# A change to a kernel

A Trainium2 kernel in Tile for eight cores. Each change is traced through the code before it is run; then its result is given, and at the end why.

## The inputs

From the reference program:

~~~python
D_MODEL = 1024
BATCH = 1
SEQ = 512
DEPTH = 1
CHUNK = 64
MIX_WIDTH = D_MODEL
LRU_WIDTH = MIX_WIDTH // 2
ATT_WIDTH = MIX_WIDTH - LRU_WIDTH
LRU_BLOCKS = 8
LRU_BLOCK_W = LRU_WIDTH // LRU_BLOCKS
CONV_W = 4
LRU_C = 8.0
ATT_HEADS = 8
ATT_HEAD_DIM = ATT_WIDTH // ATT_HEADS
Q_BLOCK = 128
D_FF = -(-8 * D_MODEL // (3 * 256)) * 256
IN_COLS = 2 * LRU_WIDTH + 3 * ATT_WIDTH
EPS = 1e-6
CONV_WIDTH = D_MODEL // 2
CONV_GROUPS = 8
CONV_K = 3
ATTN_HEADS = 8
HEAD_DIM = 64
ATTN_WIDTH = ATTN_HEADS * HEAD_DIM
N_BRANCH = 2
FFN_HIDDEN = 2816
FFN_CONV_K = 3
IN_SPLITS = (CONV_WIDTH, CONV_WIDTH, CONV_WIDTH, ATTN_WIDTH, ATTN_WIDTH, ATTN_WIDTH, ATTN_HEADS, N_BRANCH * D_MODEL)
IN_WIDTH = sum(IN_SPLITS)
_drawn_inputs = setup_float32
def setup_float32(seed=0):
    out = dict(first_inputs(seed))
    for name, value in second_inputs(seed + 1).items():
        if name != "x":
            out[name + "_2"] = value
    return out
def setup_float32(seed=0):
    import zlib
    import numpy as np
    out = dict(_drawn_inputs(seed))
    spreads = {}
    factors = {'b_rg': 8.0,
     'b_ig': 8.0,
     'norm_mix_g_2': 2.859,
     'b_gate_2': 8.0,
     'norm_ffn_g_2': 12.461,
     'norm_f_g_2': 7.704}
    for name, (base, spread) in spreads.items():
        noise = np.random.default_rng([zlib.crc32(name.encode()), seed]).standard_normal(out[name].shape)
        drawn = base * np.exp(spread * noise) if base else spread * noise
        out[name] = __import__('jax').numpy.asarray(drawn.astype(out[name].dtype))
    for name, factor in factors.items():
        out[name] = (out[name] * factor).astype(out[name].dtype)
    return out
def setup_inputs():
    return {k: jnp.asarray(v).astype(jnp.bfloat16) for k, v in setup_float32(0).items()}
~~~

## The kernel

This version passes the check below. Parts that the changes do not touch are left out, as marked.

~~~python
import concourse.bass as bass
from concourse import mybir
AF = mybir.ActivationFunctionType
OP = mybir.AluOpType
AX = mybir.AxisListType
BF = mybir.dt.bfloat16
F32 = mybir.dt.float32
GROUPS = [list(range(8))]
EPS = 1e-6
def input_shard_spec():
    return {"x": (None, ("core_a", "core_b", "hbm"), None)}
def kernel(tc, ins, outs):
    nc = tc.nc
    with tc.sbuf_pool(name="sb", bufs=1) as sb, tc.sbuf_pool(name="wk", bufs=2) as wk, \
            tc.psum_pool(name="pp", bufs=7) as pp, tc.psum_pool(name="pw", bufs=1) as pw:
        Kernel(tc, nc, ins, outs[0], sb, wk, pp, pw).run()
class Kernel:
    def __init__(self, tc, nc, ins, out, sb, wk, pp, pw):
        self.tc, self.nc, self.ins, self.out = tc, nc, ins, out
        self.sb, self.wk, self.pp, self.pw = sb, wk, pp, pw
        self.nwarm = 0
    def ps(self, name):
        return self.pp.tile([128, 512], F32, name=name, tag="ps")
    def warm(self, n, rhs=None):
        rhs = self.pt[:] if rhs is None else rhs
        cols = 1
        for d in rhs.shape[1:]:
            cols *= d
        p = self.pw.tile([128, 512], F32, name=f"warm{self.nwarm}", tag="warm")
        self.nwarm += 1
        for _ in range(n):
# ... lines 32 to 38 stand in the diff
        return self.wk.tile(shape, dt, name=name, tag=tag)
    def consts(self):
        nc = self.nc
        g = nc.gpsimd
        self.ident = self.t([128, 128], BF, "ident")
        g.memset(self.ident[:], 0.0)
        g.affine_select(out=self.ident[:], in_=self.ident[:], pattern=[[-1, 128]], compare_op=OP.not_equal,
                        fill=1.0, base=0, channel_multiplier=1)
        self.ones = self.t([128, 128], BF, "ones")
        g.memset(self.ones[:], 1.0 / 1024)
# ... lines 49 to 80 left out
    def loads(self):
        nc, ins = self.nc, self.ins
        S = nc.sync
        self.xin = self.t([64, 1024], BF, "xin")
        S.dma_start(out=self.xin[:], in_=ins["x"][0])
        self.voff = {}
        va = self.t([8, 128], BF, "va")
# ... lines 88 to 133 stand in the diff
            self.tc.add_manual_dep(d.ins, after.ins.name,
                                   mybir.DependencyInfo(mybir.DependencyClass.Sync, mybir.DependencyReason.DATA),
                                   reason="pace")
        return d
    def build_stream(self):
# ... lines 139 to 144 stand in the diff
            def get():
                if name not in W:
                    W[name] = self.t(shape, BF, name, tag=tag or name)
                return W[name]
# ... lines 149 to 172 stand in the diff
        g = tile("w2", [128, 8, 5, 64])
        gv = tile("wvf", [128, 8, 65])
        for i, b in enumerate((0, 3, 1, 4)):
            add(lambda g=g, i=i: g()[:, :, i, :], w[:, :, bass.ds(pid * 64 + b * 512, 64)])
        add(lambda: gv()[:, :, 0:64], w[:, :, bass.ds(pid * 64 + 5 * 512, 64)])
        add(lambda: gv()[:, :, 64:65], w[:, :, bass.ds(pid + 3072, 1)])
        add(lambda g=g: g()[:, :, 4, :], w[:, :, bass.ds(pid * 64 + 2 * 512, 64)])
        g = tile("w2g", [128, 8, 256])
        add(lambda g=g: g()[:, 0:4], w[:, 0:4, bass.ds(pid * 256 + 3080, 256)])
        add(lambda g=g: g()[:, 4:8], w[:, 4:8, bass.ds(pid * 256 + 3080, 256)])
# ... lines 183 to 190 stand in the diff
        nc = self.nc
        p = self.ps("vpa")
        nc.tensor.matmul(p[:, 0:8], self.va[:], self.ident[0:8, 0:8], start=True, stop=True)
        self.vta = self.t([128, 8], F32, "vta")
        nc.vector.tensor_copy(self.vta[:], p[:, 0:8])
    def vec_l(self):
        nc = self.nc
        p = self.ps("vpl")
        for h in range(2):
# ... lines 200 to 224 stand in the diff
        return ap.unsqueeze(2).to_broadcast([128, 8, 64])
    def bc_t(self, ap):
        return ap.unsqueeze(1).to_broadcast([128, 8, 64])
    def small(self, name):
        return self.w([128, 64], F32, name, "small")
    def rsqrt(self, p, out, name):
        nc = self.nc
        n = p.shape[0]
        l = self.small(name + "l")[0:n, 0:p.shape[1]]
        nc.scalar.activation(l, p, AF.Ln, bias=self.epst[0:n, 0:1])
        nc.scalar.activation(out, l, AF.Exp, scale=-0.5)
    def norm(self, x3, g, ones, name):
        nc = self.nc
        sq = [self.w([128, 4, 64], BF, f"{name}sq{i}", f"sq{i}") for i in range(2)]
        nc.scalar.activation(sq[0][:], x3[:, 0:4, :], AF.Square)
        nc.vector.tensor_tensor(sq[1][:], x3[:, 4:8, :], x3[:, 4:8, :], op=OP.mult)
        p = self.ps(name + "ms")
# ... lines 242 to 248 stand in the diff
        hs = []
        for i in range(4):
            h = self.w([128, 2, 64], BF, f"{name}h{i}", f"h{i}")
            nc.vector.tensor_tensor(h[:], xg[:, 2 * i:2 * i + 2, :], r[:].unsqueeze(1).to_broadcast([128, 2, 64]),
                                    op=OP.mult)
            hs.append(h)
        return hs
    def residual(self, xo, xn, po, g, name, scale=None):
        nc = self.nc
        hs, sq = [], []
        for i in range(2):
            h4 = slice(4 * i, 4 * i + 4)
            if scale is None:
                nc.vector.tensor_tensor(xn[:, h4], xo[:, h4], po[i], op=OP.add)
            else:
                nc.vector.scalar_tensor_tensor(xn[:, h4], po[i], scale, xo[:, h4], op0=OP.mult, op1=OP.add)
            for q in (2 * i, 2 * i + 1):
                h = self.w([128, 2, 64], BF, f"{name}h{q}", f"h{q}")
                nc.vector.tensor_tensor(h[:], xn[:, 2 * q:2 * q + 2],
                                        g[:, 2 * q:2 * q + 2].unsqueeze(2).to_broadcast([128, 2, 64]), op=OP.mult)
                hs.append(h)
# ... lines 270 to 280 left out
    def gather(self, hs, name, buf, r=None):
# ... lines 282 to 285 left out
        R = None
        if r is not None:
            R = self.t([128, 8, r.shape[1]], F32, f"{name}R", tag="R")
            pairs.append((R[:], r[:]))
        self.sends(pairs, repeat="R p f -> S p R f")
        return (lambda k: hall[k // kq][:, :, (k % kq) * 64:(k % kq) * 64 + 64]), R
    def sends(self, pairs, **kw):
        outs = [o for o, _ in pairs]
        with self.tc.collective(replica_groups=GROUPS, shared_outs=outs, sems=len(pairs)) as cc:
            incs = [cc.remote_dma_broadcast_einops(o, i, remote_sem=cc.sems[n], **kw) for n, (o, i) in enumerate(pairs)]
            for n, (o, _) in enumerate(pairs):
                cc.wait_inc(cc.sems[n], incs[n], acquire=[o])
# ... lines 298 to 301 left out
    def proj(self, p, hk, lhs, ks, M=128):
        for k in ks:
            mm = self.nc.tensor.matmul(p[0:M, :], lhs(k), hk(k), start=(k == 0), stop=(k == 7))
        return mm
    def tok_proj(self, pv3, hk, w, ks):
        for k in ks:
            for tt in range(4):
                for h in range(2):
                    mm = self.nc.tensor.matmul(pv3[h * 64:h * 64 + 64, tt, :], hk(k)[:, 2 * tt + h, :], w(k),
                                               start=(tt == 0 and k == 0), stop=(tt == 3 and k == 7))
        return mm
    def out_proj(self, w, ks, name):
        p = [self.ps(f"{name}{i}")[:, 0:256].rearrange("p (m t) -> p m t", m=4) for i in range(2)]
        n = len(ks)
        for h in range(2):
            for i, mv in enumerate(ks):
                for m in range(4):
                    mm = self.nc.tensor.matmul(p[h][:, m, :], w(i, 4 * h + m), mv, start=(i == 0 and m == 0),
                                               stop=(i == n - 1 and m == 3))
        return p, mm
# ... lines 322 to 327 left out
    def body(self):
        nc = self.nc
        self.loads()
        self.build_stream()
# ... lines 332 to 338 stand in the diff
        A.activation(jk[0][:], self.xin[:, 0:512], AF.Square, accum_out=s2[:, 0:1])
        V.scalar_tensor_tensor(jk[1][:], self.xin[:, 512:1024], 1.0, self.xin[:, 512:1024], op0=OP.mult, op1=OP.mult,
                               accum_out=s2[:, 1:2])
# ... lines 342 to 352 stand in the diff
            for k in range(4):
                for part in range(2):
                    nc.tensor.matmul(p3[:, k, :], self.xin[:, (4 * hf + k) * 128:(4 * hf + k + 1) * 128], dr[:, part, :],
                                     start=(k == 0 and part == 0), stop=(k == 3 and part == 1))
            for q in range(2):
                h = self.w([128, 2, 64], BF, f"n0h{2 * hf + q}", f"h{2 * hf + q}")
                k0 = 4 * hf + 2 * q
                V.tensor_tensor(h[:], p3[:, 2 * q:2 * q + 2],
# ... lines 361 to 366 stand in the diff
        xT = self.t([128, 8, 64], F32, "xT")
        self.vec_l()
        self.lru_params()
        A.copy(xT[:], px3)
        self.acts("exp_and_others")
        self.warm(5, self.wide(hs))
        y = self.mix1(hk)
# ... lines 374 to 380 stand in the diff
        x1 = self.t([128, 8, 64], F32, "x1")
        hs, sq = self.residual(xT, x1, po, self.v("norm_ffn", 8), "n1")
        p = self.ps("n1ms")
        self.warm(2)
        self.mean(p[:, 0:64], lambda k: self.ones[:], sq)
        r = self.small("n1r")
# ... lines 387 to 398 stand in the diff
        p = self.ps("n4ms")
        self.warm(2)
        self.mean(p[:, 0:64], lambda k: self.ones[:], sq)
        r = self.small("n4r")
# ... lines 403 to 410 stand in the diff
        self.finish(hs, sq)
    def wide(self, hs):
        return hs[0][:].unsqueeze(1).to_broadcast([128, 4, 2, 64])
    def double_norm(self, x2, hs, sq):
        nc = self.nc
        A, V, G = nc.scalar, nc.vector, nc.gpsimd
        p1, p2, p3 = self.ps("n2ms"), self.ps("n3ms"), self.ps("n3mt")
        self.warm(2)
        self.mean(p1[:, 0:64], lambda k: self.ones[:], sq)
        self.mean(p2[:, 0:64], lambda k: self.onesg[:, k, :], sq)
        for k in range(8):
            nc.tensor.matmul(p3[0:64, 0:1], sq[k // 4][:, k % 4, :], self.ones[:, 0:1], start=(k == 0), stop=False)
            nc.tensor.matmul(p3[0:64, 1:2], sq[k // 4][:, k % 4, :], self.onesg[:, k, 0:1], start=False, stop=(k == 7))
# ... lines 424 to 428 left out
        G.memset(rr[64:128, 64:65], 0.0)
        w = ((slice(0, 128), slice(0, 64), p1[:, 0:64], p2[:, 0:64]),
             (slice(0, 64), slice(64, 65), p3[0:64, 0:1], p3[0:64, 1:2]))
        for a, b, m1, m2 in w:
            A.activation(l[a, b], m1, AF.Ln, bias=self.epst[a, 0:1])
        for a, b, m1, m2 in w:
            A.activation(q[a, b], l[a, b], AF.Exp, scale=-1.0)
            V.tensor_tensor(t[a, b], m2, q[a, b], op=OP.mult)
        for a, b, m1, m2 in w:
            A.activation(t[a, b], t[a, b], AF.Ln, bias=self.epst[a, 0:1])
            V.tensor_tensor(t[a, b], t[a, b], l[a, b], op=OP.add)
        for a, b, m1, m2 in w:
            A.activation(rr[a, b], t[a, b], AF.Exp, scale=-0.5)
        A.activation(r1[:], l[:, 0:64], AF.Exp, scale=-0.5)
        hk, R = self.gather(hs, "hall2", 0, rr)
        x3 = self.t([128, 8, 64], F32, "x3", tag="xT")
        G.tensor_tensor(x3[:], x2[:], self.bc_k(self.v("norm_final", 8)), op=OP.mult)
        G.tensor_tensor(x3[:], x3[:], self.bc_t(r1[:]), op=OP.mult)
        return hk, R, x3
    def finish(self, hs, sq):
        nc = self.nc
        ob = self.t([64, 2, 8, 512], BF, "oall", tag="wo")
        oall = [ob[:, i] for i in range(2)]
        osb = [self.t([64, 512], BF, f"osb{i}") for i in range(2)]
        pf = [self.ps(f"pf{i}") for i in range(2)]
        pm = self.ps("n5ms")
        def flip(i):
            for k in range(4):
                nc.tensor.matmul(pf[i][0:64, k * 128:(k + 1) * 128], hs[2 * i + k // 2][:, k % 2, :], self.ident[:],
                                 start=(k == 0), stop=(k == 3))
        flip(0)
        self.mean_t(pm[0:64, 0:1], sq)
        flip(1)
        r = self.t([64, 1], F32, "r5")
        self.rsqrt(pm[0:64, 0:1], r[:], "n5")
        nc.vector.tensor_scalar(osb[0][:], pf[0][0:64, :], r[:, 0:1], None, op0=OP.mult)
        nc.scalar.activation(osb[1][:], pf[1][0:64, :], AF.Copy, scale=r[:, 0:1])
        self.sends([(oall[i], osb[i][:]) for i in range(2)], repeat="R p f -> S p R f")
        for i in range(2):
            nc.sync.dma_start(out=self.out[0].rearrange("(r p) f -> p r f", p=64)[:, :, i * 512:(i + 1) * 512], in_=oall[i])
    def mix1(self, hk):
        nc, ins, wi = self.nc, self.ins, self.wi
        V, A = nc.vector, nc.scalar
        LO, HI = range(4), range(4, 8)
        dg = self.t([64, 4, 2, 64], BF, "dg")
        for i in range(4):
            V.tensor_scalar(dg[:, i], self.ident[0:64, 0:64].unsqueeze(1).to_broadcast([64, 2, 64]),
                            self.vtl[0:64, i:i + 1], None, op0=OP.mult)
# ... lines 477 to 515 stand in the diff
        where = {0: ("z0", 0), 1: ("z1", 0), 2: ("z2", 0), 3: ("z1", 384)}
        zv = {j: Z[n][:, o:o + 512 - 128 * j] for j, (n, o) in where.items()}
        for j, st, sp_ in ((1, True, False), (3, False, True), (2, True, True), (0, True, True)):
# ... lines 519 to 528 stand in the diff
        for n in ("z1", "z2", "z0"):
            o, w = part[n]
            V.tensor_scalar(na[:, o:o + w], Z[n][:, 0:w], 30.0, None, op0=OP.min)
        vS = self.t([128, 4, 64], BF, "vS")
# ... lines 533 to 539 stand in the diff
        V.tensor_tensor(tri[64:128, :], gi, lg, op=OP.mult)
# ... lines 541 to 547 stand in the diff
        V.tensor_copy(vS[:], pv3)
        V.scalar_tensor_tensor(gi, tg, 1.0, lg, op0=OP.add, op1=OP.mult)
        for n in ("z1", "z2", "z0"):
            o, w = part[n]
            V.tensor_tensor(sp[:, o:o + w], Z[n][:, 0:w], na[:, o:o + w], op=OP.max)
            V.tensor_tensor(sp[:, o:o + 128], sp[:, o:o + 128], self.mask01[:], op=OP.mult)
            if n == "z1":
                V.tensor_tensor(sp[:, 384:512], sp[:, 384:512], self.mask01[:], op=OP.mult)
        A.activation(a2[:], a2[:], AF.Ln, bias=self.tiny[0:64, 0:1])
        A.activation(a2[:], a2[:], AF.Exp, scale=0.5)
        spv = {1: sp[:, 0:384], 3: sp[:, 384:512], 2: sp[:, 512:768], 0: sp[:, 768:1280]}
        at = self.t([128, 1280], BF, "at")
        atv = {1: at[:, 0:384], 3: at[:, 384:512], 2: at[:, 512:768], 0: at[:, 768:1280]}
        Sb = {n: self.ps("s" + n) for n in ("z1", "z2", "z0")}
        zv = {j: Sb[n][:, o:o + 512 - 128 * j] for j, (n, o) in where.items()}
        for j, st in ((1, True), (3, False), (2, True), (0, True)):
            nc.tensor.matmul(zv[j], kT[64:128, j * 128:(j + 1) * 128], qT[64:128, j * 128:512], start=st, stop=False)
        def suffix(j, stop):
            n = 512 - 128 * j
            nc.tensor.matmul(zv[j][:, 0:128], self.ident[:], self.kmask[:], start=False, stop=False)
# ... lines 568 to 586 left out
        A.copy(y[64:128, :], pya[64:128, :])
        return y
    def lru_params(self):
# ... lines 590 to 593 left out
        nc.scalar.activation(sv[:, 0:1], sv[:, 1:2], AF.Exp)
        nc.scalar.activation(sv[:, 0:1], sv[:, 0:1], AF.Ln, bias=1.0)
# ... lines 596 to 599 left out
    def ffn(self, hk, R, wname, oname, name, conv, p_in, p_out):
        nc = self.nc
        wi = self.W[wname]
        A, V = nc.scalar, nc.vector
        W = [128, 128, 96]
        G, U = {}, {}
        ras = []
# ... lines 607 to 634 stand in the diff
        p_in = list(p_in)
        for q in range(4):
            mm = self.proj(G[0], hk, lhs(0, 0), range(2 * q, 2 * q + 2), W[0])
            if q == 0:
                self.pump(mm, p_in.pop(0))
            mm = self.proj(U[0], hk, lhs(1, 0), range(2 * q, 2 * q + 2), W[0])
        self.pump(mm, p_in.pop(0))
        for j in (1, 2):
# ... lines 643 to 660 stand in the diff
                finish(j, g, u)
        self.acts("natural_log_exp_and_others")
        po = [self.ps(f"{name}po{h}")[:, 0:256].rearrange("p (m t) -> p m t", m=4) for h in range(2)]
        for j in range(3):
            n, wo = W[j], self.W[f"{oname}{j}"]
            for h in range(2):
                for r in range(8):
                    for m in range(4):
                        mm = nc.tensor.matmul(po[h][:, m, :], wo[0:n, r, (4 * h + m) * 128:(4 * h + m + 1) * 128],
                                              ras[j][0:n, r, :], start=(j == 0 and r == 0 and m == 0),
                                              stop=(j == 2 and r == 7 and m == 3))
                self.pump(mm, (p_out[j] + 1 - h) // 2)
        return po
    def mix2(self, hk, R):
        nc, W, w2 = self.nc, self.W, self.W["w2"]
        V, A, G = nc.vector, nc.scalar, nc.gpsimd
        wvf = W["wvf"]
        s8 = lambda ap: ap.rearrange("p (s t) -> p s t", s=8)
        RT = R[:, :, 0:64]
        rt = self.t([128, 4], F32, "rt")
        pv, pA, pB, pC = self.ps("pv2"), self.ps("p2A"), self.ps("p2B"), self.ps("p2C")
        pv3 = pv[:, 0:260].rearrange("p (t d) -> p t d", t=4)
        lV = lambda k: wvf[:, k, :]
        lA, lB, lC = (lambda k: w2[:, k, 0:2, :]), (lambda k: w2[:, k, 2:4, :]), (lambda k: w2[:, k, 4, :])
        for q in range(4):
# ... lines 686 to 698 stand in the diff
        for h in range(2):
            hs = slice(64 * h, 64 * h + 64)
            V.tensor_copy(rt[hs, :], R[0:64, :, 64].rearrange("p (t h) -> p t h", h=2)[:, :, h])
        V.tensor_tensor(s8(kT[64:128, :]), s8(pB[64:128, :]), RT[64:128], op=OP.mult)
        V.scalar_tensor_tensor(s8(qT[64:128, :]), s8(pA[64:128, :]), 0.125, RT[64:128], op0=OP.mult, op1=OP.mult)
        cbs, ccs = self.t([64, 512], F32, "cbs", tag="hl"), self.t([64, 512], F32, "ccs", tag="a2")
        A.copy(ccs[:], pB[0:64, :])
        A.copy(cbs[:], pA[0:64, :])
        G.tensor_tensor(ccs[:], ccs[:], R2[:], op=OP.mult)
        G.tensor_tensor(s8(cbs[:]), s8(cbs[:]), RT[0:64], op=OP.mult)
# ... lines 709 to 711 left out
        V.tensor_scalar(fs, fs, -1.0, self.nbf[:, 0:1], op0=OP.mult, op1=OP.add)
        V.tensor_scalar(fa, fs, 30.0, None, op0=OP.min)
        A.activation(fa, fa, AF.Exp)
        A.activation(fa, fa, AF.Ln, bias=1.0)
        self.acts("exp_and_others")
        vS = self.t([128, 4, 64], BF, "vS2", tag="vS")
        V.tensor_tensor(vS[:], pv3[:, :, 0:64], rt[:].unsqueeze(2).to_broadcast([128, 4, 64]), op=OP.mult)
        V.tensor_tensor(fm, fs, fa, op=OP.max)
# ... lines 720 to 723 left out
        V.tensor_copy(fb[:, 0], fh[:].unsqueeze(2).to_broadcast([128, 4, 128]))
        V.tensor_copy(fb[:, 1], f4[:, 3, :].unsqueeze(2).to_broadcast([128, 4, 128]))
        P, S = {}, {}
        for i in (3, 2, 1, 0):
            n = 128 * (i + 1)
            s = self.ps(f"s2{i}")
            nc.tensor.matmul(s[:, 0:n], qT[64:128, i * 128:(i + 1) * 128], kT[64:128, 0:n], start=True, stop=False)
            nc.tensor.matmul(s[:, i * 128:n], self.ident[:], self.cmask[:], start=False, stop=False)
            for hl in range(2):
                for jj in range(i + 1):
# ... lines 734 to 750 stand in the diff
            V.reciprocal(st[:, 2:3], st[:, 1:2])
            V.tensor_scalar(pe[:, 0:n], pe[:, 0:n], st[:, 2:3], None, op0=OP.mult)
# ... lines 753 to 761 left out
        weights(0, *s0)
        pu = self.ps("p2u")
# ... lines 764 to 789 stand in the diff
        for j in (3, 2, 1, 0):
            n = 512 - 128 * j
            nc.tensor.matmul(pya[64:128, j * 128:(j + 1) * 128], vS[:, j, :], pts[j][:, 0:128], start=(j == 3), stop=False)
            if j < 3:
                nc.tensor.matmul(pya[64:128, (j + 1) * 128:512], vS[:, j, :], pts[j][:, 128:n], start=False, stop=(j == 0))
# ... lines 795 to 807 stand in the diff
            ps = [self.ps(f"pca{h}{b}")[:, 0:256].rearrange("p (m t) -> p m t", m=4) for b in range(2)]
# ... lines 809 to 823 stand in the diff
~~~

## The check

Each version is built for the chip and then run in the instruction-level simulator with its race detector on. The run must end, and the outputs must be finite and agree with the reference within bounds. A version can fail by a data race, a semaphore race, a deadlock, NaN or inf, wrong values, a read of memory that it has not written, or a refusal by the build. The simulator fills memory that was never written with NaN and refuses most reads of bytes that still belong to an earlier tile. Tile gives a tile its slot at its first write; tiles of one tag take their slots in the order in which the code first writes them, while other ready work may be reordered; a deadlock over slots is found when the kernel is built.

## Change 1, to the kernel above

~~~diff
--- before.py
+++ after.py
@@ -32,7 +32,10 @@
             self.nc.tensor.matmul(p[:, 0:cols], self.ident[:], rhs, start=True, stop=True)
     def pump(self, mm, n):
         for _ in range(n):
-            self.stream.pop(0)(mm)
+            c = self.stream.pop(0)
+            c(mm)
+            while self.stream and getattr(self.stream[0], "small", False):
+                self.stream.pop(0)(mm)
     def t(self, shape, dt, name, **kw):
         return self.sb.tile(shape, dt, name=name, **kw)
     def w(self, shape, dt, name, tag):
@@ -88,46 +91,33 @@
         S.dma_start(out=va[:], in_=ins["norm_mix"][0].rearrange("(k p) -> k p", p=128))
         self.pid = pid = nc.sync.partition_id()
         self.va = va
-        vr = self.t([128, 128], BF, "vrows")
-        nc.vector.memset(vr[:], 0.0)
-        vl = self.t([8, 64], BF, "vl")
-        row = 0
-        def put(name, n, parts):
-            nonlocal row
-            self.voff[name] = row
-            for c0, cn, src in parts:
-                S.dma_start(out=vr[row:row + n, c0:c0 + cn], in_=src)
-            row += n
+        self.wi = self.t([128, 8, 5, 64], BF, "wi")
+        wsrc = ins["w_in"][0].rearrange("(k p) (b n) -> p k b n", p=128, b=5)
+        for i, b in enumerate((0, 2, 1, 3, 4)):
+            S.dma_start(out=self.wi[:, :, i, :], in_=wsrc[:, :, b, bass.ds(pid * 64, 64)])
+        vl = self.vl = self.t([8, 64], BF, "vl")
         S.dma_start(out=vl[0:4, :], in_=ins["conv_w"][0][:, bass.ds(pid * 64, 64)])
         S.dma_start(out=vl[4:5, :], in_=ins["conv_b"][:, bass.ds(pid * 64, 64)])
         S.dma_start(out=vl[5:6, :], in_=ins["b_rg"][0][bass.ds(pid, 1), :])
         S.dma_start(out=vl[6:7, :], in_=ins["b_ig"][0][bass.ds(pid, 1), :])
         S.dma_start(out=vl[7:8, :], in_=ins["lru_lambda"][:, bass.ds(pid * 64, 64)])
-        self.vl = vl
-        self.wi = self.t([128, 8, 5, 64], BF, "wi")
-        wsrc = ins["w_in"][0].rearrange("(k p) (b n) -> p k b n", p=128, b=5)
-        for i, b in enumerate((0, 2, 1, 3, 4)):
-            S.dma_start(out=self.wi[:, :, i, :], in_=wsrc[:, :, b, bass.ds(pid * 64, 64)])
         self.wg = self.t([64, 2, 64], BF, "wg")
         S.dma_start(out=self.wg[:, 0, :], in_=ins["w_rg"][0][bass.ds(pid, 1)].rearrange("a c d -> c (a d)"))
         S.dma_start(out=self.wg[:, 1, :], in_=ins["w_ig"][0][bass.ds(pid, 1)].rearrange("a c d -> c (a d)"))
-        put("gy", 8, [(0, 64, ins["norm_lru_out"][0].rearrange("(k p) -> k p", p=64)),
-                      (64, 64, ins["norm_att_out"][0].rearrange("(k p) -> k p", p=64))])
-        for nm, ap in (("norm_ffn", ins["norm_ffn"][0]), ("norm_final", ins["norm_final"]),
-                       ("norm_mix_g_2", ins["norm_mix_g_2"][0]),
-                       ("norm_ffn_g_2", ins["norm_ffn_g_2"][0]), ("norm_f_g_2", ins["norm_f_g_2"])):
-            put(nm, 8, [(0, 128, ap.rearrange("(k p) -> k p", p=128))])
-        put("b_gate", 2, [(0, 128, ins["b_gate_2"][0].rearrange("(b c) -> b c", c=128)[bass.ds(pid * 2, 2), :])])
-        put("cmw", 3, [(0, 64, ins["conv_mix_w_2"][0][:, bass.ds(pid * 64, 64)])])
-        cfw = ins["conv_ffn_w_2"][0].rearrange("k (b c) -> k b c", b=2)
-        for j in range(3):
-            n = 128 if j < 2 else 96
-            for b in range(2):
-                put(f"cfw{b}{j}", 3, [(0, n, cfw[:, b, bass.ds(pid * 352 + j * 128, n)])])
-        assert row <= 128
+    def vec_loads(self):
+        ins, G = self.ins, self.nc.gpsimd
+        self.vr1, self.vr2 = self.t([16, 128], BF, "vr1"), self.t([37, 128], BF, "vr2")
+        G.memset(self.vr2[:], 0.0)
+        self.cf = self.t([6, 352], BF, "cf")
         self.bf_bc = self.t([128, 1], BF, "bf_bc")
-        S.dma_start(out=self.bf_bc[:], in_=ins["b_f_2"][:, bass.ds(pid, 1)].to_broadcast([128, 1]))
-        self.vr = vr
+        G.dma_start(out=self.vr1[0:8, 0:64], in_=ins["norm_lru_out"][0].rearrange("(k p) -> k p", p=64))
+        G.dma_start(out=self.vr1[0:8, 64:128], in_=ins["norm_att_out"][0].rearrange("(k p) -> k p", p=64))
+        G.dma_start(out=self.vr1[8:16, :], in_=ins["norm_ffn"][0].rearrange("(k p) -> k p", p=128))
+        self.voff = {"gy": (1, 0), "norm_ffn": (1, 8), "b_gate": (2, 32), "cmw": (2, 34)}
+        for i, (nm, ap) in enumerate((("norm_final", ins["norm_final"]), ("norm_mix_g_2", ins["norm_mix_g_2"][0]),
+                                      ("norm_ffn_g_2", ins["norm_ffn_g_2"][0]), ("norm_f_g_2", ins["norm_f_g_2"]))):
+            self.voff[nm] = (2, 8 * i)
+            G.dma_start(out=self.vr2[8 * i:8 * i + 8, :], in_=ap.rearrange("(k p) -> k p", p=128))
     def dma(self, out, in_, after=None):
         d = self.nc.sync.dma_start(out=out, in_=in_)
         if after is not None:
@@ -139,6 +129,12 @@
         ins, pid = self.ins, self.pid
         st = self.stream = []
         add = lambda o, i: st.append(lambda mm: self.dma(o(), i, mm))
+        self.nvec = 0
+        def vec(o, i):
+            def go(mm):
+                self.dma(o(), i, mm)
+            go.small = True
+            st.append(go)
         W = {}
         self.W = W
         def tile(name, shape, tag=None):
@@ -149,24 +145,29 @@
             return get
         def pair(name, w0, w1, tag=None):
             g = tile(name, [128, 8, 1024], tag)
-            for s in range(0, 8, 4):
+            for s in range(0, 8, 2):
                 for h, w in enumerate((w0, w1)):
-                    add(lambda g=g, h=h, s=s: g()[h * 64:h * 64 + 64, s:s + 4, :],
-                        w.rearrange("(s p) d -> p s d", p=64)[:, s:s + 4, :])
+                    add(lambda g=g, h=h, s=s: g()[h * 64:h * 64 + 64, s:s + 2, :],
+                        w.rearrange("(s p) d -> p s d", p=64)[:, s:s + 2, :])
         def ffn_in(name, w):
             g = tile(name, [128, 8, 2, 352], "wfi")
             src = w.rearrange("(k p) (b n) -> p k b n", p=128, b=2)
-            for k in range(0, 8, 4):
+            for k in range(0, 8, 2):
                 for b in range(2):
-                    add(lambda g=g, k=k, b=b: g()[:, k:k + 4, b, :], src[:, k:k + 4, b, bass.ds(pid * 352, 352)])
+                    add(lambda g=g, k=k, b=b: g()[:, k:k + 2, b, :], src[:, k:k + 2, b, bass.ds(pid * 352, 352)])
         def ffn_out(name, w):
             src = w.rearrange("(s r) d -> r s d", s=8)
             for j in range(3):
                 n = 128 if j < 2 else 96
                 g = tile(f"{name}{j}", [128, 8, 1024], f"wfo{j}")
-                for s in range(0, 8, 2):
-                    add(lambda g=g, n=n, s=s: g()[0:n, s:s + 2, :], src[j * 128:j * 128 + n, s:s + 2, :])
+                for s in range(8):
+                    add(lambda g=g, n=n, s=s: g()[0:n, s:s + 1, :], src[j * 128:j * 128 + n, s:s + 1, :])
         pair("wo", ins["w_out"][0][0:512], ins["w_out"][0][512:1024])
+        vec(lambda: self.vr2[32:34, :],
+            ins["b_gate_2"][0].rearrange("(b c) -> b c", c=128)[bass.ds(pid * 2, 2), :])
+        vec(lambda: self.vr2[34:37, 0:64], ins["conv_mix_w_2"][0][:, bass.ds(pid * 64, 64)])
+        vec(lambda: self.cf[:], ins["conv_ffn_w_2"][0].rearrange("k (b n) -> (k b) n", b=2)[:, bass.ds(pid * 352, 352)])
+        vec(lambda: self.bf_bc[:], ins["b_f_2"][:, bass.ds(pid, 1)].to_broadcast([128, 1]))
         ffn_in("wfi", ins["w_ffn_in"][0])
         ffn_out("wfo", ins["w_ffn_out"][0])
         w = ins["w_in_2"][0].rearrange("(k p) n -> p k n", p=128)
@@ -183,8 +184,8 @@
         pair("wca", ins["w_out_conv_2"][0], ins["w_out_attn_2"][0])
         g = tile("wo2", [128, 8, 1024], "wo")
         src = ins["w_o_2"][0].rearrange("(s p) d -> p s d", p=128)
-        for q in range(0, 8, 2):
-            add(lambda g=g, q=q: g()[:, q:q + 2, :], src[:, q:q + 2, :])
+        for q in range(8):
+            add(lambda g=g, q=q: g()[:, q:q + 1, :], src[:, q:q + 1, :])
         ffn_in("wup", ins["w_up_2"][0])
         ffn_out("wd", ins["w_down_2"][0])
     def vec_a(self):
@@ -200,25 +201,37 @@
             nc.tensor.matmul(p[64 * h:64 * h + 64, 0:8], self.vl[:], self.ident[0:8, 0:8], start=True, stop=True)
         self.vtl = self.t([128, 8], F32, "vtl")
         nc.vector.tensor_copy(self.vtl[:], p[:, 0:8])
-    def vec_b(self):
-        nc = self.nc
-        p = self.ps("vps")
-        nc.tensor.matmul(p[:, 0:128], self.vr[:], self.ident[:], start=True, stop=True)
-        self.vt = self.t([128, 128], F32, "vt")
-        nc.vector.tensor_copy(self.vt[:], p[:, 0:128])
+    def vec_b1(self):
+        nc = self.nc
+        p = self.ps("vps1")
+        nc.tensor.matmul(p[:, 0:16], self.vr1[:], self.ident[0:16, 0:16], start=True, stop=True)
+        self.vt1 = self.t([128, 16], F32, "vt1")
+        nc.vector.tensor_copy(self.vt1[:], p[:, 0:16])
+    def vec_b2(self):
+        nc, G = self.nc, self.nc.gpsimd
+        p = self.ps("vps2")
+        nc.tensor.matmul(p[:, 0:37], self.vr2[:], self.ident[0:37, 0:37], start=True, stop=False)
+        for j in (2, 0, 1):
+            n = 128 if j < 2 else 96
+            nc.tensor.matmul(p[0:n, 40 + 6 * j:46 + 6 * j], self.cf[:, j * 128:j * 128 + n], self.ident[0:6, 0:6],
+                             start=False, stop=(j == 1))
+        self.vt2 = self.t([128, 58], F32, "vt2")
+        nc.vector.tensor_copy(self.vt2[:, 0:37], p[:, 0:37])
+        nc.vector.tensor_copy(self.vt2[:, 40:52], p[:, 40:52])
+        nc.vector.tensor_copy(self.vt2[0:96, 52:58], p[0:96, 52:58])
         g1 = self.v("norm_final", 8)
         self.g12 = self.t([128, 8], F32, "g12")
-        nc.gpsimd.tensor_tensor(self.g12[:], g1, self.v("norm_mix_g_2", 8), op=OP.mult)
+        G.tensor_tensor(self.g12[:], g1, self.v("norm_mix_g_2", 8), op=OP.mult)
         gs = self.t([128, 8], F32, "gs")
-        nc.gpsimd.tensor_tensor(gs[:], g1, g1, op=OP.mult)
+        G.tensor_tensor(gs[:], g1, g1, op=OP.mult)
         self.onesg = self.t([128, 8, 128], BF, "onesg")
-        nc.gpsimd.tensor_tensor(self.onesg[:], self.ones[:].unsqueeze(1).to_broadcast([128, 8, 128]),
-                                gs[:].unsqueeze(2).to_broadcast([128, 8, 128]), op=OP.mult)
-        nc.gpsimd.tensor_scalar(self.nbf[:], self.bf_bc[:], -1.0, None, op0=OP.mult)
-        nc.gpsimd.tensor_scalar(self.hbg[:], self.v("b_gate", 2), 0.5, None, op0=OP.mult)
+        G.tensor_tensor(self.onesg[:], self.ones[:].unsqueeze(1).to_broadcast([128, 8, 128]),
+                        gs[:].unsqueeze(2).to_broadcast([128, 8, 128]), op=OP.mult)
+        G.tensor_scalar(self.nbf[:], self.bf_bc[:], -1.0, None, op0=OP.mult)
+        G.tensor_scalar(self.hbg[:], self.v("b_gate", 2), 0.5, None, op0=OP.mult)
     def v(self, name, n=1, k=0, rows=128):
-        o = self.voff[name] + k
-        return self.vt[0:rows, o:o + n]
+        i, o = self.voff[name]
+        return (self.vt1 if i == 1 else self.vt2)[0:rows, o + k:o + k + n]
     def acts(self, name):
         self.nc.scalar.preload_act_table_set(name)
     def bc_k(self, ap):
@@ -242,7 +255,7 @@
         for k in range(8):
             mm = nc.tensor.matmul(p[:, 0:64], ones[:], sq[k // 4][:, k % 4, :], start=(k == 0), stop=(k == 7))
         self.last_ms = mm
-        xg = self.w([128, 8, 64], F32, name + "xg", "xg")
+        xg = self.t([128, 8, 64], F32, name + "xg", tag="x2")
         nc.vector.tensor_tensor(xg[:], x3, self.bc_k(g), op=OP.mult)
         r = self.small(name + "r")
         self.rsqrt(p[:, 0:64], r[:], name)
@@ -332,7 +345,7 @@
         W = self.W
         self.nbf, self.hbg = self.t([128, 1], F32, "nbf"), self.t([128, 2], F32, "hbg")
         self.acts("natural_log_exp_and_others")
-        self.warm(2)
+        self.warm(16, self.ident[:])
         V, A = nc.vector, nc.scalar
         s2 = self.t([64, 4], F32, "s2")
         jk = [self.t([64, 512], BF, f"jk{i}", tag=f"osb{i}") for i in range(2)]
@@ -342,11 +355,11 @@
         V.tensor_scalar(s2[:, 1:2], s2[:, 1:2], 1.0 / 1024, EPS, op0=OP.mult, op1=OP.add)
         A.activation(s2[:, 2:3], s2[:, 0:1], AF.Ln, scale=1.0 / 1024, bias=s2[:, 1:2])
         A.activation(s2[:, 3:4], s2[:, 2:3], AF.Exp, scale=-0.5)
-        self.vec_a()
         i64 = self.ident[0:64, 0:64]
         dr = self.t([64, 2, 64], BF, "dr")
         V.tensor_scalar(dr[:, 0, :], i64, s2[:, 3:4], None, op0=OP.mult)
         V.scalar_tensor_tensor(dr[:, 1, :], i64, s2[:, 3:4], dr[:, 0, :], op0=OP.mult, op1=OP.subtract)
+        self.vec_a()
         hs = []
         for hf in range(2):
             p3 = self.ps(f"pn{hf}")[:, 0:256].rearrange("p (k t) -> p k t", k=4)
@@ -361,6 +374,7 @@
                                 self.vta[:, k0:k0 + 2].unsqueeze(2).to_broadcast([128, 2, 64]), op=OP.mult)
                 hs.append(h)
         hk, _ = self.gather(hs, "hall0", 0)
+        self.vec_loads()
         px3 = self.ps("px")[:].rearrange("p (k t) -> p k t", k=8)
         for k in range(8):
             nc.tensor.matmul(px3[:, k, :], self.xin[:, k * 128:(k + 1) * 128], i64, start=(k == 0), stop=(k == 7))
@@ -374,7 +388,7 @@
         yr = self.a2a(y, "yr", "ra0")
         self.warm(6)
         ys = self.norm(yr[:], self.v("gy", 8), self.onesb, "ny")
-        self.pump(self.last_ms, 2)
+        self.pump(self.last_ms, 3)
         self.warm(4)
         po, mm = self.out_proj(lambda i, m: W["wo"][:, i, m * 128:(m + 1) * 128],
                                [ys[i // 2][:, i % 2, :] for i in range(8)], "po1")
@@ -387,12 +401,12 @@
         self.rsqrt(p[:, 0:64], r[:], "n1")
         self.acts("silu_and_others")
         hk, R = self.gather(hs, "hall1", 1, r)
-        self.warm(6, self.wide(hs))
-        po = self.ffn(hk, R, "wfi", "wfo", "f1", None, [3, 2, 1, 1, 1, 1], [3, 4, 0])
+        self.vec_b2()
+        self.warm(2, self.wide(hs))
+        po = self.ffn(hk, R, "wfi", "wfo", "f1", None, [4, 3, 3, 3, 2, 2], [7, 2, 0])
         x2 = self.t([128, 8, 64], F32, "x2", tag="x2")
         hs, sq = self.residual(x1, x2, po, self.g12, "n2")
         hk, R, x3 = self.double_norm(x2, hs, sq)
-        self.warm(6, self.wide(hs))
         x4 = self.t([128, 8, 64], F32, "x4", tag="a")
         po = self.mix2(hk, R)
         hs, sq = self.residual(x3, x4, po, self.v("norm_ffn_g_2", 8), "n4", 0.5)
@@ -403,8 +417,8 @@
         self.rsqrt(p[:, 0:64], r[:], "n4")
         self.acts("silu_and_others")
         hk, R = self.gather(hs, "hall3", 1, r)
-        self.warm(6, self.wide(hs))
-        po = self.ffn(hk, R, "wup", "wd", "f2", "cfw", [1, 1, 1, 1, 0, 0], [0, 0, 0])
+        self.warm(2, self.wide(hs))
+        po = self.ffn(hk, R, "wup", "wd", "f2", "cfw", [4, 3, 3, 2, 0, 0], [0, 0, 0])
         assert not self.stream, len(self.stream)
         x5 = self.t([128, 8, 64], F32, "x5", tag="tri")
         hs, sq = self.residual(x4, x5, po, self.v("norm_f_g_2", 8), "n5")
@@ -477,39 +491,43 @@
         hb = self.t([128, 1], F32, "hb")
         V.tensor_scalar(hb[0:64, :], self.vtl[0:64, 5:6], 0.5, None, op0=OP.mult)
         V.tensor_scalar(hb[64:128, :], self.vtl[64:128, 6:7], 0.5, None, op0=OP.mult)
-        pA, pB, pv = self.ps("pA"), self.ps("pB"), self.ps("pv")
+        self.vec_b1()
+        pX, pQ, pK, pv, pxc, pG = (self.ps(n) for n in ("pX", "pQ", "pK", "pv", "pxc", "pG"))
         pv3 = pv[:, 0:256].rearrange("p (t d) -> p t d", t=4)
-        lA, lB = (lambda k: wi[:, k, 0:2, :]), (lambda k: wi[:, k, 2:4, :])
         lV = lambda k: wi[:, k, 4, :]
+        def part(ps, b, ks):
+            for k in ks:
+                for o, p in enumerate(ps):
+                    mm = nc.tensor.matmul(p[64 * o:64 * o + 64, :], wi[:, k, b + o, :], hk(k), start=(k == 0),
+                                          stop=(k == 7))
+            return mm
         for q in range(3):
-            mm = self.proj(pA, hk, lA, range(2 * q, 2 * q + 2))
+            mm = part((pX, pQ), 0, range(2 * q, 2 * q + 2))
+            if q == 0:
+                self.pump(mm, 6)
             if q == 2:
-                self.proj(pA, hk, lA, range(6, 8))
-            self.proj(pB, hk, lB, range(2 * q, 2 * q + 2))
-            if q == 0:
-                self.pump(mm, 3)
+                part((pX, pQ), 0, range(6, 8))
+            part((pG, pK), 2, range(2 * q, 2 * q + 2))
         xp = self.t([64, 515], BF, "xp")
         V.memset(xp[:, 0:3], 0.0)
-        A.copy(xp[:, 3:515], pA[0:64, :])
+        A.copy(xp[:, 3:515], pX[0:64, :])
         qT, kT = self.t([128, 512], BF, "qT"), self.t([128, 512], BF, "kT")
-        V.tensor_scalar(qT[64:128, :], pA[64:128, :], 0.125, None, op0=OP.mult)
-        mm = self.proj(pB, hk, lB, range(6, 8))
-        self.pump(mm, 2)
-        V.tensor_copy(kT[64:128, :], pB[64:128, :])
+        V.tensor_scalar(qT[64:128, :], pQ[64:128, :], 0.125, None, op0=OP.mult)
+        mm = part((pG, pK), 2, range(6, 8))
+        self.pump(mm, 4)
+        V.tensor_copy(kT[64:128, :], pK[64:128, :])
         F = lambda nm: self.t([64, 512], F32, nm)
         ti, a, a2, hl = (F(n) for n in ("ti", "a", "a2", "hl"))
         tri, thg, g2 = (self.t([128, 512], F32, n) for n in ("tri", "thg", "g2"))
         tr = tri[0:64, :]
-        lg = pB[0:64, :]
+        lg = pG[0:64, :]
         P = nc.gpsimd
         gi = g2[64:128, :]
         A.activation(gi, lg, AF.Square)
         P.tensor_scalar(gi, gi, 0.044715, 1.0, op0=OP.mult, op1=OP.add)
-        pxc = self.ps("pxc")
         for i in range(4):
             mm = nc.tensor.matmul(pxc[:], dg[:, i].rearrange("p a c -> p (a c)"), xp[:, i:i + 512], start=(i == 0),
                                   stop=(i == 3))
-        self.pump(mm, 2)
         xc = self.t([128, 512], BF, "xc")
         V.tensor_scalar(xc[:], pxc[:], self.vtl[:, 4:5], None, op0=OP.add)
         Z = {n: self.ps(n) for n in ("z0", "z1", "z2")}
@@ -519,10 +537,8 @@
             nc.tensor.matmul(zv[j], kT[64:128, j * 128:(j + 1) * 128], qT[64:128, j * 128:512], start=st, stop=sp_)
         pri = self.ps("pri")
         mm = nc.tensor.matmul(pri[:], self.wg[:].rearrange("p a d -> p (a d)"), xc[0:64, :], start=True, stop=True)
-        self.pump(mm, 2)
+        self.pump(mm, 4)
         mm = self.tok_proj(pv3, hk, lV, range(8))
-        self.pump(mm, 2)
-        self.vec_b()
         na = self.t([128, 1280], F32, "na")
         sp = self.t([128, 1280], BF, "sp")
         part = {"z1": (0, 512), "z2": (512, 256), "z0": (768, 512)}
@@ -533,7 +549,7 @@
         sv = self.sv
         ns = sv[:, 2:3]
         A.activation(tri[:], pri[:], AF.Tanh, scale=0.5, bias=hb[:, 0:1])
-        A.activation(na[:, 0:768], na[:, 0:768], AF.Exp)
+        self.pump(A.activation(na[:, 0:768], na[:, 0:768], AF.Exp), 4)
         A.activation(na[:, 768:1280], na[:, 768:1280], AF.Exp)
         A.activation(a[:], tr, AF.Exp, scale=ns, bias=ns)
         V.scalar_tensor_tensor(ti[:], tri[64:128, :], 1.0, xc[64:128, :], op0=OP.add, op1=OP.mult)
@@ -541,7 +557,7 @@
         A.activation(thg[:], tri[:], AF.Tanh, scale=self.tsc[:, 0:1], bias=self.tsc[:, 1:2])
         th, tg = thg[0:64, :], thg[64:128, :]
         self.acts("natural_log_exp_and_others")
-        A.activation(na[:, 0:768], na[:, 0:768], AF.Ln, bias=1.0)
+        self.pump(A.activation(na[:, 0:768], na[:, 0:768], AF.Ln, bias=1.0), 2)
         A.activation(na[:, 768:1280], na[:, 768:1280], AF.Ln, bias=1.0)
         V.tensor_tensor(a2[:], a[:], a[:], op=OP.mult)
         V.scalar_tensor_tensor(a2[:], a2[:], 1.0, th, op0=OP.add, op1=OP.mult)
@@ -607,28 +623,29 @@
         def lhs(b, j):
             return lambda k: wi[:, k, b, j * 128:j * 128 + W[j]]
         r3 = R[:]
-        def scaled(p, n, name, eng):
-            u = self.w([128, 512], F32, name, "pr")
-            if eng is nc.gpsimd:
-                A.copy(u[0:n, :], p[0:n, :])
-                p = u
-            eng.tensor_tensor(u[0:n, :].rearrange("p (s t) -> p s t", s=8), p[0:n, :].rearrange("p (s t) -> p s t", s=8),
-                              r3[0:n], op=OP.mult)
+        def scaled(p, n, name, tag):
+            u = self.w([128, 512], F32, name, tag)
+            V.tensor_tensor(u[0:n, :].rearrange("p (s t) -> p s t", s=8), p[0:n, :].rearrange("p (s t) -> p s t", s=8),
+                            r3[0:n], op=OP.mult)
             return u
-        def conv_of(p, b, j, eng):
+        def conv_a(b, j):
             n = W[j]
-            u = scaled(p, n, f"{name}p{b}{j}", eng)
+            u = scaled((G, U)[b][j], n, f"{name}p{b}{j}", f"pr{b}")
             t = self.w([128, 512], F32, f"{name}t{b}{j}", f"cv{b}")
-            c = lambda i: self.v(f"{conv}{b}{j}", 1, i, n)
-            A.activation(t[0:n, :], u[0:n, :], AF.Copy, scale=c(2))
-            V.scalar_tensor_tensor(t[0:n, 1:512], u[0:n, 0:511], c(1), t[0:n, 1:512], op0=OP.mult, op1=OP.add)
-            V.scalar_tensor_tensor(t[0:n, 2:512], u[0:n, 0:510], c(0), t[0:n, 2:512], op0=OP.mult, op1=OP.add)
+            A.activation(t[0:n, :], u[0:n, :], AF.Copy, scale=self.vt2[0:n, 44 + 6 * j + b:45 + 6 * j + b])
+            return u, t
+        def conv_b(b, j, ut):
+            n, (u, t) = W[j], ut
+            for i in (1, 0):
+                c = 40 + 6 * j + 2 * i + b
+                V.scalar_tensor_tensor(t[0:n, 2 - i:512], u[0:n, 0:510 + i], self.vt2[0:n, c:c + 1], t[0:n, 2 - i:512],
+                                       op0=OP.mult, op1=OP.add)
             return t
         def finish(j, g, u):
             n = W[j]
             act = self.w([128, 512], BF, f"{name}a{j}", "act")
             A.activation(g[0:n, :], g[0:n, :], AF.Silu)
-            V.tensor_tensor(act[0:n, :], g[0:n, :], u[0:n, :], op=OP.mult)
+            (nc.gpsimd if conv and j < 2 else V).tensor_tensor(act[0:n, :], g[0:n, :], u[0:n, :], op=OP.mult)
             ras.append(self.a2a(act, f"{name}ra{j}", f"ra{j}", n))
         for j in range(3):
             G[j], U[j] = self.ps(f"{name}g{j}"), self.ps(f"{name}u{j}")
@@ -643,18 +660,17 @@
             self.pump(self.proj(G[j], hk, lhs(0, j), range(8), W[j]), p_in.pop(0))
             self.pump(self.proj(U[j], hk, lhs(1, j), range(8), W[j]), p_in.pop(0))
         if conv:
-            eng = {(0, j): nc.gpsimd if j < 2 else V for j in range(3)}
-            eng.update({(1, j): nc.gpsimd if j < 2 else V for j in range(3)})
-            c = {}
-            for j in range(3):
-                c[0, j] = conv_of(G[j], 0, j, eng[0, j])
-                if j > 0:
-                    finish(j - 1, c[0, j - 1], c[1, j - 1])
-                c[1, j] = conv_of(U[j], 1, j, eng[1, j])
-            finish(2, c[0, 2], c[1, 2])
+            order = [(0, 0), (1, 0), (0, 1), (1, 1), (0, 2), (1, 2)]
+            c, d = {order[0]: conv_a(*order[0])}, {}
+            for i, bj in enumerate(order):
+                if i < 5:
+                    c[order[i + 1]] = conv_a(*order[i + 1])
+                d[bj] = conv_b(*bj, c[bj])
+                if bj[0] == 1:
+                    finish(bj[1], d[0, bj[1]], d[bj])
         else:
             for j in range(3):
-                g = scaled(G[j], W[j], f"{name}p{j}", V)
+                g = scaled(G[j], W[j], f"{name}p{j}", "pr0")
                 u = self.w([128, 512], F32, f"{name}u{j}", "cv0")
                 V.tensor_tensor(u[0:W[j], :].rearrange("p (s t) -> p s t", s=8),
                                 U[j][0:W[j], :].rearrange("p (s t) -> p s t", s=8), r3[0:W[j]], op=OP.mult)
@@ -686,13 +702,13 @@
             ks = range(2 * q, 2 * q + 2)
             mm = self.proj(pA, hk, lA, ks)
             if q == 0:
-                self.pump(mm, 2)
+                self.pump(mm, 4)
             mm = self.proj(pB, hk, lB, ks)
-        self.pump(mm, 2)
+        self.pump(mm, 6)
         mm = self.tok_proj(pv3, hk, lV, range(8))
-        self.pump(mm, 2)
+        self.pump(mm, 4)
         mm = self.proj(pC, hk, lC, range(8), 64)
-        self.pump(mm, 2)
+        self.pump(mm, 4)
         qT, kT = self.t([128, 512], BF, "qT2", tag="qT"), self.t([128, 512], BF, "kT2", tag="kT")
         R2 = self.t([64, 512], F32, "R2", tag="ti")
         G.tensor_tensor(s8(R2[:]), RT[0:64], RT[0:64], op=OP.mult)
@@ -734,17 +750,18 @@
                     mm = nc.tensor.matmul(s[:, jj * 128:n], fb[:, hl, jj, :], self.pt[:, 0:n - jj * 128], start=False,
                                           stop=(jj == i and hl == 1))
             S[i] = s
-        self.pump(mm, 2)
+        self.pump(mm, 5)
         prod = self.t([64, 514], BF, "prod")
         V.memset(prod[:, 0:2], 0.0)
         dg = self.t([64, 3, 64], BF, "dg2")
         for i in range(3):
             V.tensor_scalar(dg[:, i, :], self.ident[0:64, 0:64], self.v("cmw", 1, i, 64), None, op0=OP.mult)
+        pe4 = self.t([128, 4, 512], BF, "pe4", tag="wi")
         def softmax(i):
             n, s = 128 * (i + 1), S[i]
             st = self.t([128, 4], F32, f"st{i}")
             V.reduce_max(st[:, 0:1], s[:, 0:n], axis=AX.X, negate=True)
-            pe = self.t([128, 512], BF, f"pe{i}", tag=["qTx", "g2x", "vv", "vw"][i])
+            pe = pe4[:, i]
             A.activation(pe[:, 0:n], s[:, 0:n], AF.Exp, bias=st[:, 0:1], accum_out=st[:, 1:2])
             return n, st, pe
         def weights(i, n, st, pe):
@@ -764,26 +781,27 @@
         for i in range(3):
             nc.tensor.matmul(pu[0:64, :], dg[:, i, :], prod[:, i:i + 512], start=(i == 0), stop=(i == 2))
         y = self.t([128, 512], BF, "y2", tag="y1")
-        gb = self.t([128, 8, 2, 64], BF, "gb", tag="sp")
+        gb = [self.t([128, 512], BF, f"gb{b}", tag=("sp", "at")[b]) for b in range(2)]
         def gate_mm(b):
             pg = self.ps(f"p2g{b}")
-            self.pump(self.proj(pg, hk, lambda k: W["w2g"][:, k, b * 128:(b + 1) * 128], range(8)), 2)
+            self.pump(self.proj(pg, hk, lambda k: W["w2g"][:, k, b * 128:(b + 1) * 128], range(8)), 3 - b)
             return pg
         def gate_act(b, pg):
-            ge = self.w([128, 512], F32, f"ge{b}", "pr")
+            ge = self.w([128, 512], F32, f"ge{b}", f"pr{b}")
             V.tensor_tensor(s8(ge[:]), s8(pg[:]), RT, op=OP.mult)
             A.activation(ge[:], ge[:], AF.Tanh, scale=0.5, bias=self.hbg[:, b:b + 1])
-            V.tensor_scalar(gb[:, :, b, :], s8(ge[:]), 1.0, None, op0=OP.add)
+            V.tensor_scalar(gb[b][:], ge[:], 1.0, None, op0=OP.add)
         pg0 = gate_mm(0)
         pya = self.ps("pya2")
         pts = {}
+        pt4 = self.t([128, 4, 512], BF, "pt4", tag="na")
         for j in (3, 2, 1, 0):
             pt = self.ps(f"pt{j}")
             n = 512 - 128 * j
             for i in range(3, j - 1, -1):
                 nc.tensor.matmul(pt[:, (i - j) * 128:(i - j + 1) * 128], P[i][:, j * 128:(j + 1) * 128], self.ident[:],
                                  start=(i == 3), stop=(i == j))
-            ptS = self.t([128, 512], BF, f"ptS{j}", tag=["pts0", "pts1", "xc", "xp"][j])
+            ptS = pt4[:, j]
             (A.copy if j % 2 == 0 else V.tensor_copy)(ptS[:, 0:n], pt[:, 0:n])
             pts[j] = ptS
         V.tensor_tensor(y[0:64, :], cbs[:], pu[0:64, :], op=OP.mult)
@@ -795,13 +813,11 @@
         A.copy(y[64:128, :], pya[64:128, :])
         yr = self.a2a(y, "yr2", "ra0")
         pg1 = gate_mm(1)
-        gate_act(0, pg0)
-        gate_act(1, pg1)
-        gr = self.t([128, 8, 2, 64], BF, "gr", tag="at")
-        self.sends([(gr[:].rearrange("p r b t -> p r (b t)"), gb[:].rearrange("p s b t -> p s (b t)"))],
-                   rearrange="R p S f -> S p R f")
+        gr = [self.t([128, 8, 64], BF, f"gr{b}", tag=f"gr{b}") for b in range(2)]
+        for b, pg in ((0, pg0), (1, pg1)):
+            gate_act(b, pg)
+            self.sends([(gr[b][:], gb[b][:].rearrange("p (s t) -> p s t", s=8))], rearrange="R p S f -> S p R f")
         self.acts("natural_log_exp_and_others")
-        g8 = gr[:].rearrange("p r b t -> p (r b) t")
         mx, m2 = self.t([128, 8, 64], F32, "mx", tag="tri"), self.t([128, 8, 64], F32, "m2", tag="g2")
         mb = [self.t([128, 4, 64], BF, f"mb{i}") for i in range(2)]
         for h in range(2):
@@ -809,15 +825,15 @@
             for r in range(8):
                 for m in range(4):
                     for b in range(2):
-                        o = 64 * b
-                        mm = nc.tensor.matmul(ps[b][:, m, :], W["wca"][o:o + 64, r, (4 * h + m) * 128:(4 * h + m + 1) * 128],
+                        o, c = 64 * b, (2 * m + h) * 128
+                        mm = nc.tensor.matmul(ps[b][:, m, :], W["wca"][o:o + 64, r, c:c + 128],
                                               yr[o:o + 64, r, :], start=(r == 0 and m == 0), stop=(r == 7 and m == 3))
-            self.pump(mm, 2)
+            self.pump(mm, 3)
             c = slice(4 * h, 4 * h + 4)
-            V.tensor_tensor(mx[:, c], ps[0], g8[:, 4 * h:4 * h + 4], op=OP.mult)
-            V.tensor_tensor(m2[:, c], ps[1], g8[:, 8 + 4 * h:12 + 4 * h], op=OP.mult)
+            V.tensor_tensor(mx[:, c], ps[0], gr[h][:, 0:4], op=OP.mult)
+            V.tensor_tensor(m2[:, c], ps[1], gr[h][:, 4:8], op=OP.mult)
             V.tensor_tensor(mb[h][:], mx[:, c], m2[:, c], op=OP.add)
-        po, mm = self.out_proj(lambda i, m: W["wo2"][:, i, m * 128:(m + 1) * 128],
+        po, mm = self.out_proj(lambda i, m: W["wo2"][:, 2 * (i % 4) + i // 4, m * 128:(m + 1) * 128],
                                [mb[i // 4][:, i % 4, :] for i in range(8)], "po2")
         self.pump(mm, 2)
         return po
~~~

### Trace

1. The hunks, in order.
   - `pump`: drains stream entries marked `small` after each pop.
   - `loads`: drops `vrows` and moves `wi` ahead of `vl`. The new `vec_loads` fills `vr1` [16,128] and part of `vr2` [37,128] from the gpsimd queue.
   - `build_stream`: adds four small entries (`vr2`, `cf`, `bf_bc`) and splits the weight DMAs finer.
   - `vec_b` becomes `vec_b1` and `vec_b2`, giving `vt1`, `vt2` and a new `v()`. `xg` moves to `sb` tag `x2`.
   - `body`: changes warm counts, call places and pump counts.
   - `mix1`: `pA`, `pB` become `pX`, `pQ`, `pG`, `pK`.
   - `ffn`: uses `conv_a`/`conv_b`, with tags `pr0`, `pr1`.
   - `mix2`: `pe4` takes tag `wi` and `pt4` tag `na`. `gb` and `gr` are split in two, and the output chunks are permuted.

2. Does the stream still empty exactly? Old entries: wo 4, wfi 4, wfo 12, w2 with wvf 7, w2g 2, wca 4, wo2 4, wup 4, wd 12, which is 53. Old pumps: mix1 11, norm 2, ffn1 9+7, mix2 8+2+4+4+2, ffn2 4, which is 53. So the left-out lines hold no pump.
   New entries: 8+8+24+7+2+8+8+8+24 = 97. New pumps: mix1 6+4+4+4+2 = 20, norm 3 (23), ffn1 4+3+3+3+2+2 = 17 (40) and 7+2 = 9 (49). Then mix2 4+6+4+4 (67), 5 (72), 3+2 (77), 3+3 (83), 2 (85), and ffn2 4+3+3+2 (97). `assert not self.stream` holds.

3. Is each weight issued before its read? The numbers are wo 1–8, wfi 9–16, wfo 17–40, w2 and wvf 41–47, w2g 48–49, wca 50–57, wo2 58–65, wup 66–73, wd 74–97.
   - `out_proj` "po1" reads wo at 23, and ffn1 reads wfi at 23.
   - Its output loop reads wfo at 40, exactly enough.
   - mix2 opens at 49 with w2, wvf and w2g complete. wca is read at 77 and wo2 at 83.
   - ffn2 starts at 85 with wup complete. wd is read at 97, again exactly enough.
   Reused tags (`wo`, `wfi`, `wfo*`) have their last earlier reader in an earlier phase, so the slots come free.

4. Are the vector rows filled before use? The second mix1 pump takes entries 7 to 10. Entry 8 is followed by the small ones, so all four drain there. `vec_loads` runs earlier, after the first gather, so `self.vr2`, `self.cf` and `self.bf_bc` exist when the lambdas run.
   `vec_b2` comes after mix1. `vr2` is memset whole, then rows 0–31 come from gpsimd, 32–33 and 34–36 from sync. `vr1` is covered by two 64-column halves and rows 8–15. All `pid` slices stay on the sync queue, where `pid` was made. Nothing is unwritten.

5. `vec_b2` puts four matmuls in one bank. The first has `start=True` on 128 partitions, columns 0–36. The others have `start=False` on columns 52–57, 40–45 and 46–51. The Trainium skill's PSUM page says `first_mm` clears the bits of the whole bank on the quadrants written, and that later writes without it overwrite where bits are clear. Columns are disjoint, so each result is clean.
   The copies read 0–36, 40–51 and `p[0:96, 52:58]` only, all written. `vt2` columns 37–39 and rows 96–127 of 52–57 stay unwritten; conv with j=2 reads `[0:96]`. Closed.

6. Are the indices right? `cf` row is 2k+b, so tap i of branch b lies at 40+6j+2i+b. `conv_a` uses 44+6j+b for tap 2, and `conv_b` uses c for taps 1 and 0 with shifts 1 and 2. `voff` gives cmw at 34 and b_gate at 32, matching the rows. `gy` and `norm_ffn` sit in `vt1`, made at the start of mix1 before `norm` reads `gy`. The `vt2` names are first used in `vec_b2` itself, and the printed uses of `g12` in the residual after ffn1 and of `onesg` in `double_norm` are both after `vec_b2`.

7. mix1 projections. `wi` slots hold blocks 0,2,1,3,4. `part((pX, pQ), 0, …)` puts slot 0 in `pX[0:64]` and slot 1 in `pQ[64:128]`; `part((pG, pK), 2, …)` does slots 2 and 3 likewise. Every reader uses the half written: `pX[0:64]`, `pQ[64:128]`, `pK[64:128]`, `pG[0:64]`. k runs 0–7 in each with start at 0 and stop at 7. The output start partition 64 matches the column tile.

8. Can seven `ps` slots deadlock in mix1? `vps1` is read at once. Then pX, pQ, pG, pK are four live. Before `pxc` the copies release pX, pQ and pK, leaving pG. `pxc` is released by `xc`. With z1, z2, z0, pri and pv the count is pG plus five, six in all. The old `vec_b` tile at that place is gone. The reads of `lg`, `pv3` and Z stand ahead of `Sb` in the code and need nothing from it. No cycle.

9. ffn tags in `wk` have two slots. Third tiles: `pr0` and `cv0` at (0,2), written after `finish(0)`; `pr1` and `cv1` at (1,2), also after `finish(0)`. The earlier holders from (0,0) and (1,0) are finished by program order, so a slot of each tag comes free. `finish` on gpsimd reads `g` and `u`, both SBUF tiles `t`, and writes SBUF `act`, so no PSUM operand reaches it. `scaled` has one PSUM input. Six of seven PSUM slots are held.

10. New tag sharing. `pe4` and `pt4` need 4096 B each; `wi` and `na` have 5120 B. Both are last read in mix1 in the printed lines. `xg` and `x2` have equal size, and `xg` is read before `x2` is written. `gb0` and `gb1` fit in `sp` and `at`, whose mix1 readers have ended. mix2 lines 709–711 and 720–723 are left out, so tags used there cannot be tested. In `wk`, `pr1` adds 4096 B and `xg` leaves 4096 B, so space changes little.

11. The gate permutation. Core r holds gate blocks 2r and 2r+1, so `gr[b][:, r]` is block 2r+b. For half h, `gr[h][:, 0:4]` is blocks 2m+h of branch 0, and `gr[h][:, 4:8]` is blocks 8+2m+h, branch 1. `c = (2 * m + h) * 128` picks the same output chunk, and `mb[h][:, m]` is chunk 2m+h. `wo2` is indexed `2 * (i % 4) + i // 4` for `mb[i // 4][:, i % 4]`, the same chunk. Correct. Each `gr` has a tag of its own, so no older reader can meet the remote writes.

12. Remaining places. `self.pump(A.activation(…), 4)` needs an object with `.ins`, as matmul results have; the DMAs it paces feed only later phases, so no loop forms. `warm(16, self.ident[:])` writes 128 columns of a private bank. `vec_a` still precedes the first use of `vta`.

13. No fault was found. The riskiest new access is the `vec_b2` read of `vr2` and `cf`, filled by paced stream entries; it closes with `while self.stream and getattr(self.stream[0], "small", False)` running at entry 8 inside mix1. The residual risk is tag use in unseen mix2 lines. The forecast is a pass.

Verdict before the run: it passes the check (chance of passing: 83 in 100).

### Result

The version passed the check.

## Why change 1 passed

A near version read memory that it had not written, or went out of bounds:

~~~text
concourse.bass_interp.WorkerFailure: Worker process crashed during simulation: 1 (exit code 1), 2 (exit code 1), 3 (exit code 1), 4 (exit code 1), 5 (exit code 1), 6 (exit code 1), 7 (exit code 1), 8 (exit code 1)
Worker 1 raised RuntimeError: Attempt to read data for sbuf tensor vr2_243 (id: 39) accessed memory that's partially uninitialized
(The other workers' errors are in this exception's `raised`, and on stderr.)
~~~

From that version to this one:

~~~diff
--- before.py
+++ after.py
@@ -108,4 +108,5 @@
         ins, G = self.ins, self.nc.gpsimd
         self.vr1, self.vr2 = self.t([16, 128], BF, "vr1"), self.t([37, 128], BF, "vr2")
+        G.memset(self.vr2[:], 0.0)
         self.cf = self.t([6, 352], BF, "cf")
         self.bf_bc = self.t([128, 1], BF, "bf_bc")
@@ -211,8 +212,8 @@
         p = self.ps("vps2")
         nc.tensor.matmul(p[:, 0:37], self.vr2[:], self.ident[0:37, 0:37], start=True, stop=False)
-        for j in range(3):
+        for j in (2, 0, 1):
             n = 128 if j < 2 else 96
             nc.tensor.matmul(p[0:n, 40 + 6 * j:46 + 6 * j], self.cf[:, j * 128:j * 128 + n], self.ident[0:6, 0:6],
-                             start=False, stop=(j == 2))
+                             start=False, stop=(j == 1))
         self.vt2 = self.t([128, 58], F32, "vt2")
         nc.vector.tensor_copy(self.vt2[:, 0:37], p[:, 0:37])
~~~

The easiest place to break was `vr2`. Its matmul in `vec_b2` reads all of `[37, 128]`, but the row `vec(lambda: self.vr2[34:37, 0:64], ...)` fills only columns 0 to 63 of rows 34 to 36. The other 64 columns of those three rows get bytes from one line alone, `G.memset(self.vr2[:], 0.0)`, which stands ahead of the loads into that tile.

The near version lacks that memset, and its message names `vr2` as "partially uninitialized". The rule is the checker's: such a read of never-written SBUF is refused. The message names the tensor, not the instruction, but the `vr2` matmul is the tile's only reader: the tile is new in this change, and the lines left out are untouched by it.

The near version differs also in the order of the `cf` matmuls, `for j in range(3)` against `for j in (2, 0, 1)`. The message does not concern that. With j=2 last, the matmul carrying `stop` covers 96 partitions; now it covers 128. Whether the old order would fail is not run.

Elsewhere the stream count closes: 97 weight entries against 97 pumps, and the pump that issues entry 8 in `mix1` also drains the four small loads, before `vec_b2`.

On a chip. No chip run of this version is shown, and a pass in the simulator leaves that open.

The trace in hindsight. The forecast was right. Step 4 decided it, with "`vr2` is memset whole". Its row list, rows "32–33 and 34–36 from sync", omits that rows 34–36 receive only columns 0–63, so the memset is what makes the read legal; step 13 then credits the `small` drain instead, which is needed but not sufficient.

Step 8's count holds up to `pv`. `pv` takes its slot only at its first write, in `tok_proj`, and `pri` needs `xc`, whose read releases `pxc`; so pG, z1, z2, z0, pri and pv make six of the seven slots. Step 10's list of left-out `mix2` lines misses a third range, 753 to 761.

The result settles the doubts over tags in the left-out `mix2` lines and the object passed to `pump` in step 12, which was a guess.

To carry over. When a table of loaded rows is split or moved, check each matmul operand by columns as well as rows: a load narrower than the tile needs the rest written, by another load or a memset, before the full-width read.
